# A change to a kernel

A Trainium2 kernel in raw Bass for eight cores. Each change is traced through the code before it is run; then its result is given, and at the end why.

## The inputs

From the reference program:

~~~python
D_MODEL = 4096
BATCH = 1
SEQ = 256
DEPTH = 2
CHUNK = 64
N_META = 16
EPS = 1e-6
NEG_INF = -1e30
A_HEADS = 32
A_KV_HEADS = 4
HEAD_DIM = 64
A_WIDTH = A_HEADS * HEAD_DIM
KV_WIDTH = A_KV_HEADS * HEAD_DIM
WINDOW = 128
WINDOW_CHUNKS = WINDOW // CHUNK
POOL_WINDOWS = (2, 4, 8, 16)
B_GROUPS = len(POOL_WINDOWS)
B_WIDTH = D_MODEL - A_WIDTH
B_GROUP_WIDTH = B_WIDTH // B_GROUPS
C_WIDTH = D_MODEL
CONV_WIDTH = 31
REL_BUCKETS = 32
REL_MAX_DIST = 128
N_EVEN = (DEPTH + 1) // 2
N_ODD = DEPTH // 2
AB_IN = A_WIDTH + 2 * KV_WIDTH + A_WIDTH + B_WIDTH + B_WIDTH
AB_SPLITS = (A_WIDTH, A_WIDTH + KV_WIDTH, A_WIDTH + 2 * KV_WIDTH,
             2 * A_WIDTH + 2 * KV_WIDTH, 2 * A_WIDTH + 2 * KV_WIDTH + B_WIDTH)
C_IN = 3 * C_WIDTH
kernel_name = "hybrid_swa_pool_conformer_trunk"
_drawn_inputs = setup_inputs
def setup_inputs(seed: int = 0) -> dict:
    key = jax.random.key(seed)
    ks = jax.random.split(key, 20)
    f32 = jnp.float32
    nrm = lambda k, shape, s: jax.random.normal(k, shape, f32) * s
    return {
        "x": nrm(ks[0], (BATCH, SEQ, D_MODEL), 1.0),
        "meta_tokens": nrm(ks[1], (N_META, D_MODEL), 1.0),
        "norm_g": 1.0 + nrm(ks[2], (DEPTH, D_MODEL), 0.02),
        "final_norm_g": 1.0 + nrm(ks[3], (D_MODEL,), 0.02),
        "rel_bias": nrm(ks[4], (REL_BUCKETS, A_HEADS), 0.5),
        "w_in_ab": nrm(ks[5], (N_EVEN, D_MODEL, AB_IN), D_MODEL ** -0.5),
        "attn_sinks": nrm(ks[6], (N_EVEN, A_HEADS), 0.5),
        "w_pool": nrm(ks[7], (N_EVEN, B_GROUPS, B_GROUP_WIDTH, B_GROUP_WIDTH), B_GROUP_WIDTH ** -0.5),
        "pool_scale": 1.0 + nrm(ks[8], (N_EVEN, B_WIDTH), 0.05),
        "w_out_ab": nrm(ks[9], (N_EVEN, A_WIDTH + B_WIDTH, D_MODEL), (A_WIDTH + B_WIDTH) ** -0.5),
        "w_in_c": nrm(ks[10], (N_ODD, D_MODEL, C_IN), D_MODEL ** -0.5),
        "dw_w": nrm(ks[11], (N_ODD, CONV_WIDTH, C_WIDTH), CONV_WIDTH ** -0.5),
        "dw_b": nrm(ks[12], (N_ODD, C_WIDTH), 0.02),
        "ln_g": 1.0 + nrm(ks[13], (N_ODD, C_WIDTH), 0.02),
        "ln_b": nrm(ks[14], (N_ODD, C_WIDTH), 0.02),
        "w_out_c": nrm(ks[15], (N_ODD, C_WIDTH, D_MODEL), C_WIDTH ** -0.5),
    }
def setup_inputs(seed=0):
    import zlib
    import numpy as np
    out = dict(_drawn_inputs(seed))
    spreads = {}
    factors = {'norm_g': 3.877,
     'final_norm_g': 8.048,
     'attn_sinks': 64.0,
     'pool_scale': 3.112,
     'dw_b': 4.754,
     'ln_g': 38.569,
     'ln_b': 37.122}
    for name, (base, spread) in spreads.items():
        noise = np.random.default_rng([zlib.crc32(name.encode()), seed]).standard_normal(out[name].shape)
        drawn = base * np.exp(spread * noise) if base else spread * noise
        out[name] = __import__('jax').numpy.asarray(drawn.astype(out[name].dtype))
    for name, factor in factors.items():
        out[name] = (out[name] * factor).astype(out[name].dtype)
    return out
~~~

## The kernel

This version passes the check below. Parts that the changes do not touch are left out, as marked.

~~~python
from contextlib import ExitStack
import math
import numpy as np
import concourse.bass as bass
from concourse import mybir
F32 = mybir.dt.float32
ALU = mybir.AluOpType
ACT = mybir.ActivationFunctionType
AX = mybir.AxisListType
P = 128
D = 4096
KB = D // P
CORES = 8
META, SEQ, CHUNK = 16, 256, 64
OUT = SEQ // CORES
OWN = 2 * OUT
LEAD = 16
HEADS, KV, HD = 32, 4, 64
SCALE = HD ** -0.5
TAPS = 31
POOL_W = (2, 4, 8, 16)
EPS = 1e-6
NEG = -1e30
BUCKETS = 32
SEG = (160, 32, META)
SEG_AT = (0, 160, 192)
KEYS = sum(SEG)
OWN_AT = SEG[0] - OWN
HN0 = OWN_AT - LEAD
HN = LEAD + OWN
OH_AT = (0, SEG[0] + OWN - 1, SEG[0] + SEG[1] + 2 * (OWN - 1))
OHS = KEYS + 3 * (OWN - 1)
PAIRS = HEADS // 2
BIAS_KEYS = 32
BIAS_BANKS = math.ceil(KEYS / BIAS_KEYS)
BGROUP = P // BUCKETS
ROUNDS = 4
RPAIRS = PAIRS // ROUNDS
RING = 12
CH = 2048
STRIP = 512
UNITS = [("q", 2, 16), ("kv", 1, 8), ("u", 2, 16), ("ga", 2, 16), ("pool", 2, 2), ("gb", 2, 16), ("out0", 4, 16),
         ("glu", 8, 16), ("gc", 2, 32), ("out1", 2, 32)]
NCH = {_n: _w for _n, _k, _w in UNITS}
CHUNKS = sum(_k * _w for _n, _k, _w in UNITS)
COLS = {}
NCOL = 0
for _n, _k in (("g0", KB), ("mask", KEYS), ("inv", 4 * OWN), ("sink", PAIRS), ("g1", KB), ("lng", KB), ("lnb", KB),
               ("dwb", KB), ("pscale", KB // 2), ("dww", KB * TAPS)):
    COLS[_n] = NCOL
    NCOL += _k
EARLY = COLS["g1"]
MATS = ("ident", "same_own", "own_to_out", "same_out")
KV_AFTER = (("q", 0, 12), ("q", 1, 0), ("q", 1, 4), ("q", 1, 8), ("q", 1, 12), ("u", 0, 0), ("u", 0, 4), ("u", 0, 7))
def streamed():
    order = []
    for name, k, n in UNITS:
        for i in range(k):
            for j in range(n if name != "kv" else 0):
                order.append((name, i, j))
                if (name, i, j) in KV_AFTER:
                    order.append(("kv", 0, KV_AFTER.index((name, i, j))))
    return order
PLACE = {chunk: c for c, chunk in enumerate(streamed())}
def place(name, k, j):
    return PLACE[name, k, j]
ROW = 4
SINGLE = 4
def transfers():
    out, c = [], 0
    while c < CHUNKS:
        n = 1 if c + ROW > CHUNKS - SINGLE else ROW
        out.append((c, n))
        c += n
    return out
LANDED = {}
_count = [0] * RING
for _c, _n in transfers():
    _count[_c % RING] += 16
    LANDED.update({_c + _i: (_c % RING, _count[_c % RING]) for _i in range(_n)})
def end(name, k):
    return place(name, k, NCH[name] - 1) + 1
def build(nc, wstream, xt, cols_in, oh_in, relb_in, mats_in, gf_in, out):
    with ExitStack() as ctx:
        def sb(name, shape):
            return ctx.enter_context(nc.sbuf_tensor(name, shape, F32))
        def sem(name):
            return ctx.enter_context(nc.semaphore(name))
# ... lines 89 to 94 left out
        h = sb("h", [P, 4, STRIP])
        own_store = sb("own", [P, KB * HN])
        hown = own_store[:, :].rearrange("p (k t) -> p k t", k=KB)
        h1T = own_store[:, 0:KB * OWN].rearrange("p (k t) -> p k t", k=KB)
        pa = sb("pool_sum_a", [P, 8, HN])
        pb = sb("pool_sum_b", [P, 8, HN])
# ... lines 101 to 111 left out
        lg = sb("logits", [P, RPAIRS, KEYS])
        pt = sb("probs_t", [P, 2, STRIP])
        sga = q_store
        small = sb("small", [P, 8, RPAIRS])
# ... lines 116 to 127 left out
        def carve(n, start=None):
            nonlocal at
            at = at if start is None else start
            at += n
            assert at <= 10752
            return work[:, at - n:at]
        xT = carve(KB * KEYS, 0).rearrange("p (k t) -> p k t", k=KB)
        sq = carve(2 * 4 * KEYS).rearrange("p (s k t) -> p s k t", s=2, k=4)
        sq_sum = carve(8 * KEYS).rearrange("p (g t) -> p g t", g=8)
        ya = carve(2 * STRIP, 0).rearrange("p (n c) -> p n c", n=2)
# ... lines 138 to 142 left out
        dT = carve(2 * STRIP).rearrange("p (n b c) -> p n b c", n=2, b=4)
        yb = carve(2 * STRIP).rearrange("p (n c) -> p n c", n=2)
# ... lines 145 to 152 left out
        ps = ctx.enter_context(nc.psum_tensor("ps", [P, 8, STRIP], F32))
        def col(name, i=0, n=1):
            return cols[:, COLS[name] + i:COLS[name] + i + n]
        def mat(name):
            return mats[:, MATS.index(name), :]
        def blocks(name, k0, n, t):
            return col(name, k0, n).unsqueeze(2).broadcast_to([P, n, t])
        raw_full = [sem(f"raw_full{s}") for s in range(RING)]
        chunks_used = sem("chunks_used")
# ... lines 162 to 184 left out
        q_copied = sem("q_copied")
        q_turned = sem("q_turned")
        qT_ready = sem("qT_ready")
        kT_ready = sem("kT_ready")
        v_ready = sem("v_ready")
        s_done = sem("scores_done")
        s_out = sem("scores_out")
# ... lines 192 to 195 left out
        pt_ready = sem("probs_t_ready")
        pv_done = sem("pv_done")
        ya_out = sem("attention_out")
        d_copied = sem("pooled_u_copied")
        d_turned = sem("pooled_u_turned")
        dT_ready = sem("pooled_u_t_ready")
        gate_a = sem("gate_a_ready")
        gate_b = sem("gate_b_ready")
        ya_ready = sem("ya_ready")
        yb_ready = sem("yb_ready")
        y_turned = sem("y_turned")
# ... lines 207 to 236 left out
        def _(sp):
            for g in range(8):
                sp.dma_start(xT[:, 4 * g:4 * g + 4, :], xt[:, 4 * g:4 * g + 4, :]).then_inc(x_loaded[g], 16)
            for c, n in transfers():
                if c + n > RING:
                    sp.wait_ge(chunks_used, c + n - RING)
                sp.dma_start(raw[:, c % RING:c % RING + n, :].rearrange("p n w -> p (n w)"),
                             wstream[:, c:c + n, :].rearrange("p n w -> p (n w)")).then_inc(raw_full[c % RING], 16)
            for m in range(2):
                sp.wait_ge(out_ready[m], 1)
                sp.dma_start(out[:, m, :], gf[:, m, :]).then_inc(out_done, 16)
            sp.wait_ge(out_done, 32)
        @block.gpsimd
        def _(pool):
            nc.gpsimd.memset(relb[:, :, :], 0.0).then_inc(relb_clear, 1)
            nc.gpsimd.memset(ones[:, :], 1.0).then_inc(ones_set, 1)
        @block.tensor
        def _(pe):
            def landed(c):
                slot, count = LANDED[c]
                pe.wait_ge(raw_full[slot], count)
            def unit(name, k, bank, stationary, free=None, hooks=(), ready=(), onto=None):
                hooks, ready = dict(hooks), dict(ready)
                n = NCH[name]
                strips = 4 if n == KB else 2
                rows = P // strips
                per = CH // (STRIP * strips)
                k_blocks = n * per
                for j in range(n):
                    for task in hooks.get(j, ()):
                        task()
                    if j == 0 and free:
                        pe.wait_ge(*free)
                    if j == 0 and onto is not None:
                        nc.tensor.matmul(ps[:, bank, :], mat("ident"), onto, start=True, stop=False)
                    if j in ready:
                        pe.wait_ge(*ready[j])
                    c = place(name, k, j)
                    landed(c)
                    for kk in range(per):
                        kb = per * j + kk
                        for s in range(strips):
                            w = raw[:, c % RING, STRIP * (strips * kk + s):STRIP * (strips * kk + s + 1)]
                            mm = nc.tensor.matmul(ps[rows * s:rows * s + rows, bank, :], stationary(kb, s), w,
                                                  start=kb == 0 and onto is None, stop=kb == k_blocks - 1)
                    mm.then_inc(chunks_used, 1)
            def input_squares():
                pe.wait_ge(ones_set, 1)
                for g in range(8):
                    pe.wait_ge(sq_added, g + 1)
                    mm = nc.tensor.matmul(ps[:, 4, 0:KEYS], ones[:, :], sq_sum[:, g, :], start=g == 0, stop=g == 7)
                mm.then_inc(sq_summed, 1)
                pe.wait_ge(mats_in_s, 16)
                for kb in range(KB):
                    rows, at_ = slice(64 * (kb // 4 % 2), 64 * (kb // 4 % 2) + 64), P * (kb % 4)
                    mm = nc.tensor.matmul(ps[rows, kb // 8, at_:at_ + P], xT[:, kb, OWN_AT:OWN_AT + OWN],
                                          mat("ident"), start=True, stop=True)
                mm.then_inc(h_turned0, 1)
            def bias_product(t):
                def task():
                    pe.wait_ge(tables_in, 16 * (1 + BGROUP))
                    if t >= 3:
                        pe.wait_ge(bias_out, t - 2)
                    for k in range(BIAS_KEYS * t, min(BIAS_KEYS * t + BIAS_KEYS, KEYS), BGROUP):
                        s = max(i for i in range(3) if k >= SEG_AT[i])
                        o = OH_AT[s] + SEG[s] - 1 - (k - SEG_AT[s])
                        at_ = PAIRS * (k - BIAS_KEYS * t)
                        for half in range(2):
                            mm = nc.tensor.matmul(ps[64 * half:64 * half + 64, 5 + t % 3, at_:at_ + BGROUP * PAIRS],
                                                  oh[:, o:o + OWN], relb[:, half, :], start=True, stop=True)
                    mm.then_inc(bias_mm, 1)
                return task
            def turn(bank, src, done, *waits):
                def task():
                    for s, n in waits:
                        pe.wait_ge(s, n)
                    for b in range(4):
                        tr = nc.tensor.transpose(ps[:, bank, P * b:P * b + P], src[:, P * b:P * b + P], mat("ident"))
                    tr.then_inc(done, 1)
                return task
            def scores(r, *waits):
                def task():
                    pe.wait_ge(qT_ready, r // 2 + 1)
                    for s, n in waits:
                        pe.wait_ge(s, n)
                    for par in range(2):
                        rows = slice(64 * par, 64 * par + 64)
                        for b in range(2):
                            for half in range(2):
                                mm = nc.tensor.matmul(
                                    ps[64 * half:64 * half + 64, 4 + par, KEYS * b:KEYS * b + KEYS],
                                    qT[rows, r // 2, 2 * (r % 2) + b, OWN * half:OWN * half + OWN],
                                    kT[rows, 2 * (r // 2) + half, :], start=True, stop=True)
                    mm.then_inc(s_done, 1)
                return task
            def probs_turn(r, *waits):
                def task():
                    pe.wait_ge(exp_done, r + 1)
                    for s, n in waits:
                        pe.wait_ge(s, n)
                    for e in range(RPAIRS):
                        nc.tensor.transpose(ps[:, 6, P * e:P * e + P], lg[:, e, 0:P], mat("ident"))
                        tr = nc.tensor.transpose(ps[0:KEYS - P, 7, P * e:P * e + P], lg[:, e, P:KEYS], mat("ident"))
                    tr.then_inc(p_turned, 1)
                return task
            def weighted_values(r):
                def task():
                    pe.wait_ge(pt_ready, r + 1)
                    pe.wait_ge(s_out, r + 1)
                    for e in range(RPAIRS):
                        par, b = e // 2, e % 2
                        for half in range(2):
                            o = ps[64 * half:64 * half + 64, 4, HD * (2 * b + par):HD * (2 * b + par) + HD]
                            lhs = slice(P * e + OWN * half, P * e + OWN * half + OWN)
                            kv = slice(HD * (2 * (r // 2) + half), HD * (2 * (r // 2) + half) + HD)
                            nc.tensor.matmul(o, pt[:, 0, lhs], v[:, 0, kv], start=True, stop=False)
                            mm = nc.tensor.matmul(o, pt[0:KEYS - P, 1, lhs], v[0:KEYS - P, 1, kv],
                                                  start=False, stop=True)
                    mm.then_inc(pv_done, 1)
                return task
            def keys_values(j):
                def task():
                    if j == 0:
                        pe.wait_ge(win_ready, KB)
                        pe.wait_ge(bias_out, BIAS_BANKS)
                    c = place("kv", 0, j)
                    landed(c)
                    for kk in range(4):
                        kb = 4 * j + kk
                        w = raw[:, c % RING, STRIP * kk:STRIP * kk + STRIP]
                        first, last = kb == 0, kb == KB - 1
                        for b in range(2):
                            nc.tensor.matmul(ps[:, 4 + b, 0:KEYS], w[:, P * b:P * b + P], xT[:, kb, :],
                                             start=first, stop=last)
                        nc.tensor.matmul(ps[:, 6, 0:KV * HD], xT[:, kb, 0:P], w[:, KV * HD:], start=first, stop=last)
                        mm = nc.tensor.matmul(ps[0:KEYS - P, 7, 0:KV * HD], xT[:, kb, P:KEYS], w[:, KV * HD:],
                                              start=first, stop=last)
                    mm.then_inc(chunks_used, 1)
                return task
            def hidden_sums():
                pe.wait_ge(h_squared, 4)
                nc.tensor.matmul(ps[:, 4, 0:4], mat("same_own"), ssq[:, :], start=True, stop=True)
                nc.tensor.matmul(ps[:, 4, 4:8], mat("own_to_out"), ssq[:, :], start=True, stop=True)\
                    .then_inc(rms1_mm, 1)
            def channel_sums(src, bank, ready, n, done):
                def task():
                    pe.wait_ge(ready, n)
                    for kb in range(KB):
                        mm = nc.tensor.matmul(ps[:, bank, 0:OUT], ones[:, :], src[:, kb, :],
                                              start=kb == 0, stop=kb == KB - 1)
                    mm.then_inc(done, 1)
                return task
            def spread_gain():
                pe.wait_ge(gf_in_s, 16)
                pe.wait_ge(centred, 1)
                pe.wait_ge(var_ready, 3)
                for m in range(2):
                    mm = nc.tensor.matmul(ps[:, 4 + m, :], gf_rows[:, 0:P],
                                          gf_rows[:, P + STRIP * m:P + STRIP * m + STRIP], start=True, stop=True)
                mm.then_inc(gf_mm, 1)
            input_squares()
            def own(kb, s):
                return hown[:, kb, LEAD:HN]
            def kv_hooks(name, k):
                return {j + 1: [keys_values(i)] for i, (n, m, j) in enumerate(KV_AFTER) if (n, m) == (name, k)}
            unit("q", 0, 0, own, free=(h_in, 1), ready={j: (hn_ready, 2 * j + 2) for j in range(16)},
                 hooks=kv_hooks("q", 0) | {1 + 3 * t // 2: [bias_product(t)] for t in range(BIAS_BANKS)})
            unit("q", 1, 1, own, free=(h_in, 2), hooks=kv_hooks("q", 1) | {
                2: [turn(2, q[:, 0, :], q_turned, (q_copied, 1), (h_in, 3))]})
            unit("u", 0, 2, lambda kb, s: hp0[:, s, kb, :], free=(qT_ready, 1), ready={0: (pooled, 8)},
                 hooks=kv_hooks("u", 0) | {
                10: [turn(6, q[:, 1, :], q_turned, (q_copied, 2), (v_ready, 1)), scores(0, (kT_ready, 1))],
                15: [probs_turn(0, (qT_ready, 2))]})
            unit("u", 1, 3, lambda kb, s: hp1[:, s, kb, :], free=(h_in, 4), ready={0: (pooled, 16)}, hooks={
                1: [weighted_values(0)], 3: [scores(1, (ya_out, 1))], 8: [probs_turn(1, (pt_ready, 1))],
                11: [weighted_values(1)], 13: [turn(5, d[:, 0, :], d_turned, (d_copied, 1), (s_out, 2))]})
            unit("ga", 0, 0, own, hooks={
                2: [scores(2, (ya_out, 2), (dT_ready, 1))], 7: [probs_turn(2, (pt_ready, 2))],
                10: [weighted_values(2)], 12: [turn(5, d[:, 1, :], d_turned, (d_copied, 2), (s_out, 3))]})
            unit("ga", 1, 1, own, hooks={
                2: [scores(3, (ya_out, 3), (dT_ready, 2))], 7: [probs_turn(3, (pt_ready, 3))],
                10: [weighted_values(3)]})
            for n in range(2):
                unit("pool", n, 2 + n, lambda kb, s: dT[:, n, kb, OWN * s:OWN * s + OWN], free=(d_copied, n + 1))
            unit("gb", 0, 0, own, free=(gate_a, 1), hooks={
                4: [turn(6, ya[:, 0, :], y_turned, (ya_ready, 1), (pt_ready, 4))],
                8: [turn(7, ya[:, 1, :], y_turned, (ya_ready, 2))]})
            unit("gb", 1, 1, own, free=(gate_a, 2), hooks={
                6: [turn(4, yb[:, 0, :], y_turned, (yb_ready, 1), (ya_out, 4))]})
            for n in range(4):
                unit("out0", n, (2 + n) % 4, lambda kb, s: yT[:, kb, :],
                     free=((yb_ready, 1), (yb_ready, 2), (gate_b, 1), (gate_b, 2))[n],
                     ready={0: (yT_ready, 3), 12: (yT_ready, 4)} if n == 0 else (),
                     hooks={4: [turn(5, yb[:, 1, :], y_turned, (yb_ready, 2))] if n == 0 else
                            [turn(6 + (n - 1) % 2, h[:, n - 1, :], h_turned, (h_ready, n),
                                  (yT_ready if n < 3 else h1T_ready, (1, 2, 1)[n - 1]))]})
            def h1(kb, s):
                return h1T[:, kb, :]
            for n in range(4):
                hooks_v = {4: [turn(5, u[:, (n - 1) % 2, :], u_turned, (u_ready, n),
                                    (uT_ready, n - 1) if n > 1 else (yT_ready, 4))]} if n else \
                    {2: [hidden_sums], 4: [turn(7, h[:, 3, :], h_turned, (h_ready, 4), (h1T_ready, 2))]}
                unit("glu", 2 * n, (2 + 2 * n) % 4, h1, free=(h_ready, 1 + 2 * n) if n < 2 else (u_ready, n - 1),
                     hooks=hooks_v, ready={0: (h1T_ready, 3), 12: (h1T_ready, 4)} if n == 0 else ())
                unit("glu", 2 * n + 1, (3 + 2 * n) % 4, h1,
                     free=(h_ready, 2 + 2 * n) if n < 2 else (sig_done, n - 1))
            def h1_out(kb, s):
                return h1T[:, kb, OWN - OUT:OWN]
            unit("gc", 0, 2, h1_out, free=(u_ready, 3), hooks={
                3: [turn(5, u[:, 1, :], u_turned, (u_ready, 4), (uT_ready, 3))],
                16: [channel_sums(y, 4, conv_done, 4, ln_mean_mm)],
                24: [channel_sums(sqc, 5, ln_squared, 1, ln_var_mm)]})
            unit("gc", 1, 3, h1_out, free=(sig_done, 3), hooks={
                6: [turn(6, sgc[:, 0, :], c_turned, (gate_c, 1))], 12: [spread_gain]})
            def yc(kb, s):
                return ycT[:, kb, :]
            pe.wait_ge(h1q_ready, 1)
            unit("out1", 0, 0, yc, free=(u_ready, 4), onto=h1q[:, 0, :], ready={0: (yc_ready, 1), 16: (yc_ready, 2)}, hooks={
                4: [turn(7, sgc[:, 1, :], c_turned, (gate_c, 2))]})
            unit("out1", 1, 1, yc, free=(sig_done, 4), onto=h1q[:, 1, :])
            pe.wait_ge(h2_squared, 2)
            pe.wait_ge(gf_ready, 1)
# ... lines 459 to 461 left out
        def _(dve):
            steps = 0
            def after(ins):
                nonlocal steps
                steps += 1
                ins.then_inc(dve_step, 1)
                return steps
            def variance(src, r):
                nc.vector.tensor_scalar(r[:, 0, :], src, 1.0 / D, EPS, ALU.mult, ALU.add).then_inc(var_ready, 1)
            def inverse_root(k, r):
                var, t, root = r[:, 0, :], r[:, 1, :], r[:, 2, :]
                dve.wait_ge(root_ready, k)
                n = after(nc.vector.reciprocal(root, root))
                dve.wait_ge(dve_step, n)
                n = after(nc.vector.tensor_tensor(t, root, root, ALU.mult))
                dve.wait_ge(dve_step, n)
                n = after(nc.vector.scalar_tensor_tensor(t, t, -0.5, var, ALU.mult, ALU.mult))
                dve.wait_ge(dve_step, n)
                return nc.vector.scalar_tensor_tensor(root, t, 1.5, root, ALU.add, ALU.mult)
            def bias_masked(t):
                k0, k1 = BIAS_KEYS * t, min(BIAS_KEYS * t + BIAS_KEYS, KEYS)
                n = k1 - k0
                dve.wait_ge(bias_mm, t + 1)
                nc.vector.tensor_tensor(
                    bias[:, :, k0:k1], ps[:, 5 + t % 3, 0:PAIRS * n].rearrange("p (k j) -> p j k", j=PAIRS),
                    col("mask", k0, n).unsqueeze(1).broadcast_to([P, PAIRS, n]), ALU.add).then_inc(bias_out, 1)
            def pool_tokens(n):
                for k0 in range(0, KB, 8):
                    src = hown[:, k0:k0 + 8, :]
                    a, w = src, 1
                    for f in range(2):
                        while w < POOL_W[2 * n + f]:
                            b = pb if a is pa else pa
                            i = after(nc.vector.tensor_tensor(b[:, :, 2 * w - 1:], a[:, :, 2 * w - 1:],
                                                              a[:, :, w - 1:HN - w], ALU.add))
                            dve.wait_ge(dve_step, i)
                            a, w = b, 2 * w
                        inv = col("inv", OWN * (2 * n + f), OWN).unsqueeze(1).broadcast_to([P, 8, OWN])
                        dst = hp[n][:, f, k0:k0 + 8, :]
                        i = after(nc.vector.tensor_tensor(dst, a[:, :, LEAD:], inv, ALU.mult))
                        dve.wait_ge(dve_step, i)
                        nc.vector.tensor_tensor(dst, dst, src[:, :, LEAD:], ALU.subtract).then_inc(pooled, 1)
            def softmax_max(r):
                n, b0 = r // 2, 2 * (r % 2)
                tab = bias[:, 8 * n:8 * n + 8, :].rearrange("p (a b) k -> p a b k", a=2)[:, :, b0:b0 + 2, :]
                sink = col("sink", 8 * n, 8).rearrange("p (a b) -> p a b", a=2)[:, :, b0:b0 + 2]
                def two(x):
                    return x.rearrange("p (a b) -> p a b", a=2)
                dve.wait_ge(s_done, r + 1)
                nc.vector.scalar_tensor_tensor(
                    lg[:, :, :].rearrange("p (a b) k -> p a (b k)", a=2), ps[:, 4:6, 0:2 * KEYS], SCALE,
                    tab.rearrange("p a b k -> p a (b k)"), ALU.mult, ALU.add).then_inc(s_out, 1)
                dve.wait_ge(s_out, r + 1)
                i = after(nc.vector.tensor_reduce(mx, lg[:, :, :], AX.X, ALU.max))
                dve.wait_ge(dve_step, i)
                i = after(nc.vector.tensor_tensor(two(mx), two(mx), sink, ALU.max))
                dve.wait_ge(dve_step, i)
                nc.vector.tensor_scalar(nm, mx, -1.0, None, ALU.mult).then_inc(nm_ready, 1)
                dve.wait_ge(nm_ready, r + 1)
                nc.vector.tensor_tensor(two(sd), two(nm), sink, ALU.add).then_inc(sd_ready, 1)
            def softmax_sum(r):
                dve.wait_ge(exp_done, r + 1)
                i = after(nc.vector.tensor_tensor(tot, sm, es, ALU.add))
                dve.wait_ge(dve_step, i)
                return after(nc.vector.reciprocal(rec, tot))
            def attention_out(r, i):
                dve.wait_ge(pv_done, r + 1)
                dve.wait_ge(dve_step, i)
                o = 256 * (r % 2)
                nc.vector.tensor_tensor(
                    ya[:, r // 2, o:o + 256].rearrange("p (b a c) -> p b a c", b=2, a=2),
                    ps[:, 4, 0:256].rearrange("p (b a c) -> p b a c", b=2, a=2),
                    rec.rearrange("p (a b) -> p b a", a=2).unsqueeze(3).broadcast_to([P, 2, 2, HD]),
                    ALU.mult).then_inc(ya_out, 1)
            def turned(bank):
                return ps[:, bank, :].rearrange("p (b f t) -> p f b t", b=4, f=2)
            def by_strip(x, k0):
                return x[:, k0:k0 + 8, :].rearrange("p (f b) t -> p f b t", f=2)
            def scaled(name, k0):
                return by_strip(blocks(name, k0, 8, OWN), 0)
            for g in range(8):
                dve.wait_ge(sq_ready, g + 1)
                nc.vector.tensor_reduce(sq_sum[:, g, :], sq[:, g % 2, :, :].rearrange("p k t -> p t k"), AX.X, ALU.add)\
                    .then_inc(sq_added, 1)
            dve.wait_ge(sq_summed, 1)
            variance(ps[:, 4, 0:KEYS], root0)
            i = after(inverse_root(1, root0))
            dve.wait_ge(dve_step, i)
            dve.wait_ge(cols_in_s, 16)
            rstd0 = root0[:, 2, :]
            for kb in range(KB):
                nc.vector.scalar_tensor_tensor(hown[:, kb, :], xT[:, kb, HN0:HN0 + HN], col("g0", kb),
                                               rstd0[:, HN0:HN0 + HN], ALU.mult, ALU.mult).then_inc(hn_ready, 1)
            dve.wait_ge(h_turned0, 1)
            for kb in range(KB):
                dve.wait_ge(hn_ready, kb + 1)
                nc.vector.scalar_tensor_tensor(xT[:, kb, :], xT[:, kb, :], col("g0", kb), rstd0, ALU.mult, ALU.mult)\
                    .then_inc(win_ready, 1)
            for t in range(BIAS_BANKS):
                bias_masked(t)
            pool_tokens(0)
            dve.wait_ge(chunks_used, end("kv", 0))
            for kv in range(KV):
                src = ps[64 * (kv % 2):64 * (kv % 2) + 64, 4 + kv // 2, 0:KEYS]
                for half in range(2):
                    ins = nc.vector.tensor_copy(kT[64 * half:64 * half + 64, kv, :], src)
            ins.then_inc(kT_ready, 1)
            dve.wait_ge(bias_out, BIAS_BANKS)
            for r in range(ROUNDS):
                softmax_max(r)
                i = softmax_sum(r)
                if r == 0:
                    pool_tokens(1)
                attention_out(r, i)
            for n in range(2):
                dve.wait_ge(gate_a, n + 1)
                dve.wait_ge(ya_out, 4)
                nc.vector.tensor_tensor(ya[:, n, :], ya[:, n, :], sga[:, n, :], ALU.mult).then_inc(ya_ready, 1)
            for n in range(2):
                dve.wait_ge(y_turned, n + 1)
                nc.vector.tensor_copy(by_strip(yT, 8 * n), turned(6 + n)).then_inc(yT_ready, 1)
            for n in range(2):
                dve.wait_ge(gate_b, n + 1)
                nc.vector.tensor_tensor(yb[:, n, :], ps[:, 2 + n, :], sga[:, n, :], ALU.mult).then_inc(yb_ready, 1)
                dve.wait_ge(y_turned, n + 3)
                dve.wait_ge(late_in, 16)
                nc.vector.tensor_tensor(by_strip(yT, 16 + 8 * n), turned(4 + n), scaled("pscale", 8 * n), ALU.mult)\
                    .then_inc(yT_ready, 1)
            def hidden(n):
                dve.wait_ge(chunks_used, end("out0", n))
                nc.vector.tensor_tensor(h[:, n, :], ps[:, (2 + n) % 4, :], h[:, n, :], ALU.add).then_inc(h_ready, 1)
            def hidden_t(n):
                dve.wait_ge(h_turned, n + 1)
                nc.vector.tensor_tensor(by_strip(h1T, 8 * n), turned(6 + n % 2), scaled("g1", 8 * n), ALU.mult)\
                    .then_inc(h1T_ready, 1)
            for n in range(4):
                hidden(n)
                if n < 3:
                    hidden_t(n)
            dve.wait_ge(rms1_mm, 1)
            i = after(nc.vector.tensor_reduce(ssum[:, :], ps[:, 4, 0:8].rearrange("p (v n) -> p v n", v=2), AX.X,
                                              ALU.add))
# ... lines 604 to 608 left out
            for s in range(4):
                ins = nc.vector.tensor_copy(h1q[OUT * s:OUT * s + OUT, :, :],
                                            h[64 * (s % 2) + OUT:64 * (s % 2) + OWN, s // 2::2, :])
            ins.then_inc(h1q_ready, 1)
            def glu(n):
                dve.wait_ge(sig_done, n + 1)
                dve.wait_ge(rstd1_ready, 1)
                nc.vector.scalar_tensor_tensor(u[:, n % 2, :], ps[:, (2 + 2 * n) % 4, :], root1[:, 2, 0:1], sg[:, n % 2, :],
                                               ALU.mult, ALU.mult).then_inc(u_ready, 1)
            def convolve(n):
                dve.wait_ge(uT_ready, n + 1)
                for f in range(2):
                    k0 = 8 * n + 4 * f
                    first = uT[:, n % 2, 4 * f:4 * f + 4, OWN - OUT - TAPS + 1:OWN]
                    windows = bass.AP(first.tensor, first.offset, [first.ap[0], first.ap[1], (1, OUT), (1, TAPS)])
                    taps = col("dww", TAPS * k0, 4 * TAPS).rearrange("p (k s) -> p k s", k=4).unsqueeze(2)
                    i = after(nc.vector.tensor_tensor(prod, windows, taps.broadcast_to([P, 4, OUT, TAPS]), ALU.mult))
                    dve.wait_ge(dve_step, i)
                    i = after(nc.vector.tensor_reduce(y[:, k0:k0 + 4, :], prod, AX.X, ALU.add))
                    dve.wait_ge(dve_step, i)
                yn = y[:, 8 * n:8 * n + 8, :]
                nc.vector.tensor_tensor(yn, yn, blocks("dwb", 8 * n, 8, OUT), ALU.add).then_inc(conv_done, 1)
            for n in range(4):
                glu(n)
                convolve(n)
            def tokens(row):
                return row.unsqueeze(1).broadcast_to([P, KB, OUT])
            dve.wait_ge(ln_mean_mm, 1)
            i = after(nc.vector.tensor_scalar(mu[:, :], ps[:, 4, 0:OUT], 1.0 / D, None, ALU.mult))
# ... lines 638 to 644 left out
            dve.wait_ge(dve_step, i)
            i = after(nc.vector.tensor_tensor(y, y, blocks("lng", 0, KB, OUT), ALU.mult))
            dve.wait_ge(dve_step, i)
            nc.vector.tensor_tensor(y, y, blocks("lnb", 0, KB, OUT), ALU.add).then_inc(ln_scaled, 1)
            dve.wait_ge(ln_silu, 1)
            for m in range(2):
# ... lines 651 to 666 left out
        def _(act):
            def copy(dst, src, done):
                nc.scalar.activation(dst, src, ACT.Copy).then_inc(done, 1)
            def root(k, r):
                act.wait_ge(var_ready, k)
                nc.scalar.activation(r[:, 2, :], r[:, 0, :], ACT.Sqrt).then_inc(root_ready, 1)
# ... lines 673 to 677 left out
            act.dma_start(mats[:, :, :], mats_in).then_inc(mats_in_s, 16)
            act.dma_start(cols[:, 0:EARLY], cols_in[:, 0:EARLY]).then_inc(cols_in_s, 16)
            for g in range(8):
                act.wait_ge(x_loaded[g], 16)
                if g >= 2:
                    act.wait_ge(sq_added, g - 1)
                nc.scalar.activation(sq[:, g % 2, :, :], xT[:, 4 * g:4 * g + 4, :], ACT.Square).then_inc(sq_ready, 1)
            root(1, root0)
            act.dma_start(cols[:, EARLY:], cols_in[:, EARLY:]).then_inc(late_in, 16)
            act.wait_ge(h_turned0, 1)
            for n in range(4):
                copy(h[:, n, :], ps[:, n, :], h_in)
            def q_copy(n):
                act.wait_ge(chunks_used, end("q", n))
                copy(q[:, n, :], ps[:, n, :], q_copied)
            def q_t(n):
                act.wait_ge(q_turned, n + 1)
                copy(qT[:, n, :, :].rearrange("p b c -> p (b c)"), ps[:, (2, 6)[n], :], qT_ready)
            q_copy(0)
            q_t(0)
            q_copy(1)
            act.wait_ge(chunks_used, end("kv", 0))
            nc.scalar.activation(v[0:KEYS - P, 1, :], ps[0:KEYS - P, 7, 0:KV * HD], ACT.Copy)
            copy(v[:, 0, :], ps[:, 6, 0:KV * HD], v_ready)
            q_t(1)
            def exps(r):
                act.wait_ge(nm_ready, r + 1)
                for e in range(RPAIRS):
                    nc.scalar.activation(lg[:, e, :], lg[:, e, :], ACT.Exp, bias=nm[:, e:e + 1],
                                         accum_out=sm[:, e:e + 1])
                act.wait_ge(sd_ready, r + 1)
                nc.scalar.activation(es, sd, ACT.Exp).then_inc(exp_done, 1)
            def probs_t(r):
                act.wait_ge(p_turned, r + 1)
                nc.scalar.activation(pt[0:KEYS - P, 1, :], ps[0:KEYS - P, 7, :], ACT.Copy)
                copy(pt[:, 0, :], ps[:, 6, :], pt_ready)
            def d_copy(n):
                act.wait_ge(chunks_used, end("u", n))
                copy(d[:, n, :], ps[:, 2 + n, :], d_copied)
            def d_t(n):
                act.wait_ge(d_turned, n + 1)
                copy(dT[:, n, :, :].rearrange("p b c -> p (b c)"), ps[:, 5, :], dT_ready)
            def gate_silu(name, n, bank, done):
                act.wait_ge(chunks_used, end(name, n))
                nc.scalar.activation(sga[:, n, :], ps[:, bank, :], ACT.Silu).then_inc(done, 1)
            exps(0)
            probs_t(0)
            for n in range(2):
                d_copy(n)
                exps(n + 1)
                probs_t(n + 1)
                d_t(n)
            gate_silu("ga", 0, 0, gate_a)
            exps(3)
            probs_t(3)
            gate_silu("ga", 1, 1, gate_a)
            act.wait_ge(s_out, ROUNDS)
            act.dma_start(gf_rows, gf_in).then_inc(gf_in_s, 16)
            for n in range(2):
                act.wait_ge(ya_ready, 2)
                gate_silu("gb", n, n, gate_b)
            for n in range(4):
                act.wait_ge(h_ready, n + 1)
                if n:
                    act.wait_ge(h_squared, n)
                nc.scalar.activation(sqh, h[:, n, :], ACT.Square, accum_out=ssq[:, n:n + 1]).then_inc(h_squared, 1)
            root(2, root1)
            act.wait_ge(rstd1_ready, 1)
            for n in range(4):
                act.wait_ge(chunks_used, end("glu", 2 * n + 1))
                if n >= 2:
                    act.wait_ge(u_ready, n - 1)
                nc.scalar.activation(sg[:, n % 2, :], ps[:, (3 + 2 * n) % 4, :], ACT.Sigmoid, scale=root1[:, 2, 0:1])\
                    .then_inc(sig_done, 1)
                act.wait_ge(u_turned, n + 1)
                if n >= 2:
                    act.wait_ge(conv_done, n - 1)
                copy(uT[:, n % 2, :, :].rearrange("p (f b) t -> p f b t", f=2),
                     ps[:, 5, :].rearrange("p (b f t) -> p f b t", b=4, f=2), uT_ready)
            act.wait_ge(centred, 1)
# ... lines 758 to 761 left out
            for m in range(2):
                act.wait_ge(chunks_used, end("gc", m))
                nc.scalar.activation(sgc[:, m, :], ps[:, 2 + m, :], ACT.Silu, scale=root1[:, 2, 1:2]).then_inc(gate_c, 1)
            act.wait_ge(gf_mm, 1)
            copy(gf[:, :, :], ps[:, 4:6, :], gf_ready)
            for m in range(2):
                act.wait_ge(chunks_used, end("out1", m))
                if m:
                    nc.scalar.activation(warm[:, :], ones[:, 0:1], ACT.Sqrt)
# ... lines 771 to 776 left out
def buckets(rel):
    n = np.abs(rel)
    nf = np.maximum(n, 1).astype(np.float32)
    large = 8 + (np.log(nf / np.float32(8)) / np.float32(math.log(16.0)) * np.float32(8)).astype(np.int32)
    return np.where(rel > 0, 16, 0) + np.where(n < 8, n, np.minimum(large, 15))
def core_tables(core):
    q0 = META + OUT * core - OUT
    seg0 = (q0 + OWN - SEG[0], q0 + OWN if core % 2 == 0 else q0 + OWN - SEG[0] - SEG[1], 0)
    keys = np.concatenate([np.arange(a, a + n) for a, n in zip(seg0, SEG)])
    queries = q0 + np.arange(OWN)
    chunk_q, chunk_k = (queries - META) // CHUNK, (keys - META) // CHUNK
    band = (keys[None] >= META) & (queries[:, None] >= META) & (chunk_k[None] <= chunk_q[:, None]) \
        & (chunk_k[None] >= chunk_q[:, None] - 1)
    seen = np.where(np.arange(KEYS)[None] >= SEG_AT[2], True, band)
    mask = np.where(seen, 0.0, NEG).astype(np.float32)
    rel = np.concatenate([a + n - 1 - np.arange(n + OWN - 1) - q0 for a, n in zip(seg0, SEG)])
    wide = np.concatenate([np.full(BGROUP, -1), buckets(rel)])
    onehot = np.concatenate([wide[None, BGROUP - j:BGROUP - j + OHS] == np.arange(BUCKETS)[:, None]
# ... lines 795 to 797 left out
def kernel(**inputs):
    import concourse.bacc as bacc
    from concourse.bass_utils import run_bass_kernel_spmd
    a = {k: np.asarray(v) for k, v in inputs.items()}
    w_ab, w_c = a["w_in_ab"][0], a["w_in_c"][0]
    def two(w, n):
        cut = w.reshape(w.shape[0] // 256, 2, P, n, 1024)
        return cut.transpose(3, 0, 2, 1, 4).reshape(-1, P, CH)
    def four(w):
        return w.reshape(KB, P, 2, CH).transpose(2, 0, 1, 3).reshape(-1, P, CH)
    kv = w_ab[:, 2048:2560].reshape(8, 4, P, STRIP).transpose(0, 2, 1, 3).reshape(8, P, CH)
    wp = a["w_pool"][0]
    glu = np.stack([w_c[:, :D].reshape(D, 4, 1024), w_c[:, D:2 * D].reshape(D, 4, 1024)], 2).reshape(D, 2 * D)
    parts = {"q": two(w_ab[:, 0:2048], 2), "kv": kv, "u": two(w_ab[:, 4608:6656], 2), "ga": two(w_ab[:, 2560:4608], 2),
             "pool": np.concatenate([two(np.concatenate([wp[2 * n], wp[2 * n + 1]], 1), 1) for n in range(2)]),
             "gb": two(w_ab[:, 6656:8704], 2), "out0": two(a["w_out_ab"][0], 4), "glu": two(glu, 8),
             "gc": four(w_c[:, 2 * D:]), "out1": four(a["w_out_c"][0])}
    wstream = np.stack([parts[name][NCH[name] * k + j] for name, k, j in streamed()], 1)
    def chan(v):
        return v.reshape(-1, P).T
# ... lines 818 to 840 left out
    aps = {k: nc.dram_tensor(k, v.shape, F32, kind="ExternalInput").ap() for k, v in in_maps[0].items()}
    out = nc.dram_tensor("out_t", (P, 2, STRIP), F32, kind="ExternalOutput").ap()
# ... lines 843 to 845 left out
    parts = [np.asarray(r.results[c]["out_t"]).reshape(4, OUT, 2, STRIP).transpose(1, 2, 0, 3).reshape(OUT, D)
             for c in range(CORES)]
    return np.concatenate(parts, 0).reshape(1, SEQ, D)
~~~

## The check

Each version is built for the chip and then run in the instruction-level simulator with its race detector on. The run must end, and the outputs must be finite and agree with the reference within bounds. A version can fail by a data race, a semaphore race, a deadlock, NaN or inf, wrong values, a read of memory that it has not written, or a refusal by the build. The simulator fills memory that was never written with NaN and refuses most reads of bytes that still belong to an earlier tile.

## Change 1, to the kernel above

~~~diff
--- before.py
+++ after.py
@@ -39,10 +39,12 @@
 RING = 12
 CH = 2048
 STRIP = 512
-UNITS = [("q", 2, 16), ("kv", 1, 8), ("u", 2, 16), ("ga", 2, 16), ("pool", 2, 2), ("gb", 2, 16), ("out0", 4, 16),
-         ("glu", 8, 16), ("gc", 2, 32), ("out1", 2, 32)]
-NCH = {_n: _w for _n, _k, _w in UNITS}
-CHUNKS = sum(_k * _w for _n, _k, _w in UNITS)
+UNITS = {"q": (2, 16), "kv": (1, 8), "u": (2, 16), "ga": (2, 16), "pool": (2, 2), "gb": (2, 16), "out0": (4, 16),
+         "glu": (8, 16), "gc": (2, 32), "out1": (2, 32)}
+STAGES = ([("q", 0), ("q", 1), ("u", 0), ("ga", 0), ("ga", 1), ("u", 1), ("gb", 0), ("pool", 0), ("pool", 1), ("gb", 1)]
+          + [(name, k) for name in ("out0", "glu", "gc", "out1") for k in range(UNITS[name][0])])
+NCH = {name: n for name, (_, n) in UNITS.items()}
+CHUNKS = sum(k * n for k, n in UNITS.values())
 COLS = {}
 NCOL = 0
 for _n, _k in (("g0", KB), ("mask", KEYS), ("inv", 4 * OWN), ("sink", PAIRS), ("g1", KB), ("lng", KB), ("lnb", KB),
@@ -51,15 +53,14 @@
     NCOL += _k
 EARLY = COLS["g1"]
 MATS = ("ident", "same_own", "own_to_out", "same_out")
-KV_AFTER = (("q", 0, 12), ("q", 1, 0), ("q", 1, 4), ("q", 1, 8), ("q", 1, 12), ("u", 0, 0), ("u", 0, 4), ("u", 0, 7))
+KV_AFTER = (("q", 1, 3), ("q", 1, 9), ("q", 1, 14), ("u", 0, 5), ("u", 0, 11), ("ga", 0, 1), ("ga", 0, 6), ("ga", 0, 10))
 def streamed():
     order = []
-    for name, k, n in UNITS:
-        for i in range(k):
-            for j in range(n if name != "kv" else 0):
-                order.append((name, i, j))
-                if (name, i, j) in KV_AFTER:
-                    order.append(("kv", 0, KV_AFTER.index((name, i, j))))
+    for name, k in STAGES:
+        for j in range(NCH[name]):
+            order.append((name, k, j))
+            if (name, k, j) in KV_AFTER:
+                order.append(("kv", 0, KV_AFTER.index((name, k, j))))
     return order
 PLACE = {chunk: c for c, chunk in enumerate(streamed())}
 def place(name, k, j):
@@ -400,29 +401,29 @@
             def kv_hooks(name, k):
                 return {j + 1: [keys_values(i)] for i, (n, m, j) in enumerate(KV_AFTER) if (n, m) == (name, k)}
             unit("q", 0, 0, own, free=(h_in, 1), ready={j: (hn_ready, 2 * j + 2) for j in range(16)},
-                 hooks=kv_hooks("q", 0) | {1 + 3 * t // 2: [bias_product(t)] for t in range(BIAS_BANKS)})
+                 hooks={2 + 2 * t: [bias_product(t)] for t in range(BIAS_BANKS)})
             unit("q", 1, 1, own, free=(h_in, 2), hooks=kv_hooks("q", 1) | {
                 2: [turn(2, q[:, 0, :], q_turned, (q_copied, 1), (h_in, 3))]})
             unit("u", 0, 2, lambda kb, s: hp0[:, s, kb, :], free=(qT_ready, 1), ready={0: (pooled, 8)},
-                 hooks=kv_hooks("u", 0) | {
-                10: [turn(6, q[:, 1, :], q_turned, (q_copied, 2), (v_ready, 1)), scores(0, (kT_ready, 1))],
-                15: [probs_turn(0, (qT_ready, 2))]})
+                 hooks=kv_hooks("u", 0))
+            unit("ga", 0, 0, own, hooks=kv_hooks("ga", 0) | {
+                13: [turn(6, q[:, 1, :], q_turned, (q_copied, 2), (v_ready, 1)), scores(0, (kT_ready, 1))]})
+            unit("ga", 1, 1, own, hooks={
+                1: [probs_turn(0, (qT_ready, 2))], 4: [weighted_values(0)], 6: [scores(1, (ya_out, 1))],
+                10: [probs_turn(1, (pt_ready, 1))], 13: [weighted_values(1)], 15: [scores(2, (ya_out, 2))]})
             unit("u", 1, 3, lambda kb, s: hp1[:, s, kb, :], free=(h_in, 4), ready={0: (pooled, 16)}, hooks={
-                1: [weighted_values(0)], 3: [scores(1, (ya_out, 1))], 8: [probs_turn(1, (pt_ready, 1))],
-                11: [weighted_values(1)], 13: [turn(5, d[:, 0, :], d_turned, (d_copied, 1), (s_out, 2))]})
-            unit("ga", 0, 0, own, hooks={
-                2: [scores(2, (ya_out, 2), (dT_ready, 1))], 7: [probs_turn(2, (pt_ready, 2))],
-                10: [weighted_values(2)], 12: [turn(5, d[:, 1, :], d_turned, (d_copied, 2), (s_out, 3))]})
-            unit("ga", 1, 1, own, hooks={
-                2: [scores(3, (ya_out, 3), (dT_ready, 2))], 7: [probs_turn(3, (pt_ready, 3))],
-                10: [weighted_values(3)]})
+                3: [probs_turn(2, (pt_ready, 2))], 6: [weighted_values(2)], 8: [scores(3, (ya_out, 3))],
+                10: [turn(5, d[:, 0, :], d_turned, (d_copied, 1), (s_out, 4))],
+                12: [probs_turn(3, (pt_ready, 3))], 15: [weighted_values(3)]})
+            unit("gb", 0, 0, own, free=(gate_a, 1), hooks={
+                1: [turn(5, d[:, 1, :], d_turned, (d_copied, 2), (dT_ready, 1))],
+                5: [turn(6, ya[:, 0, :], y_turned, (ya_ready, 1), (pt_ready, 4))],
+                9: [turn(7, ya[:, 1, :], y_turned, (ya_ready, 2))]})
             for n in range(2):
-                unit("pool", n, 2 + n, lambda kb, s: dT[:, n, kb, OWN * s:OWN * s + OWN], free=(d_copied, n + 1))
-            unit("gb", 0, 0, own, free=(gate_a, 1), hooks={
-                4: [turn(6, ya[:, 0, :], y_turned, (ya_ready, 1), (pt_ready, 4))],
-                8: [turn(7, ya[:, 1, :], y_turned, (ya_ready, 2))]})
+                unit("pool", n, 2 + n, lambda kb, s: dT[:, n, kb, OWN * s:OWN * s + OWN], free=(d_copied, n + 1),
+                     ready={0: (dT_ready, n + 1)})
             unit("gb", 1, 1, own, free=(gate_a, 2), hooks={
-                6: [turn(4, yb[:, 0, :], y_turned, (yb_ready, 1), (ya_out, 4))]})
+                8: [turn(4, yb[:, 0, :], y_turned, (yb_ready, 1), (ya_out, 4))]})
             for n in range(4):
                 unit("out0", n, (2 + n) % 4, lambda kb, s: yT[:, kb, :],
                      free=((yb_ready, 1), (yb_ready, 2), (gate_b, 1), (gate_b, 2))[n],
@@ -485,8 +486,8 @@
                 nc.vector.tensor_tensor(
                     bias[:, :, k0:k1], ps[:, 5 + t % 3, 0:PAIRS * n].rearrange("p (k j) -> p j k", j=PAIRS),
                     col("mask", k0, n).unsqueeze(1).broadcast_to([P, PAIRS, n]), ALU.add).then_inc(bias_out, 1)
-            def pool_tokens(n):
-                for k0 in range(0, KB, 8):
+            def pool_tokens(n, *parts):
+                for k0 in parts:
                     src = hown[:, k0:k0 + 8, :]
                     a, w = src, 1
                     for f in range(2):
@@ -559,7 +560,7 @@
                     .then_inc(win_ready, 1)
             for t in range(BIAS_BANKS):
                 bias_masked(t)
-            pool_tokens(0)
+            pool_tokens(0, 0, 8, 16, 24)
             dve.wait_ge(chunks_used, end("kv", 0))
             for kv in range(KV):
                 src = ps[64 * (kv % 2):64 * (kv % 2) + 64, 4 + kv // 2, 0:KEYS]
@@ -569,10 +570,11 @@
             dve.wait_ge(bias_out, BIAS_BANKS)
             for r in range(ROUNDS):
                 softmax_max(r)
-                i = softmax_sum(r)
-                if r == 0:
-                    pool_tokens(1)
-                attention_out(r, i)
+                if r < 2:
+                    pool_tokens(1, 16 * r)
+                attention_out(r, softmax_sum(r))
+                if r < 2:
+                    pool_tokens(1, 16 * r + 8)
             for n in range(2):
                 dve.wait_ge(gate_a, n + 1)
                 dve.wait_ge(ya_out, 4)
@@ -582,6 +584,7 @@
                 nc.vector.tensor_copy(by_strip(yT, 8 * n), turned(6 + n)).then_inc(yT_ready, 1)
             for n in range(2):
                 dve.wait_ge(gate_b, n + 1)
+                dve.wait_ge(chunks_used, end("pool", n))
                 nc.vector.tensor_tensor(yb[:, n, :], ps[:, 2 + n, :], sga[:, n, :], ALU.mult).then_inc(yb_ready, 1)
                 dve.wait_ge(y_turned, n + 3)
                 dve.wait_ge(late_in, 16)
@@ -693,9 +696,16 @@
             def q_t(n):
                 act.wait_ge(q_turned, n + 1)
                 copy(qT[:, n, :, :].rearrange("p b c -> p (b c)"), ps[:, (2, 6)[n], :], qT_ready)
+            def d_copy(n):
+                act.wait_ge(chunks_used, end("u", n))
+                copy(d[:, n, :], ps[:, 2 + n, :], d_copied)
+            def d_t(n):
+                act.wait_ge(d_turned, n + 1)
+                copy(dT[:, n, :, :].rearrange("p b c -> p (b c)"), ps[:, 5, :], dT_ready)
             q_copy(0)
             q_t(0)
             q_copy(1)
+            d_copy(0)
             act.wait_ge(chunks_used, end("kv", 0))
             nc.scalar.activation(v[0:KEYS - P, 1, :], ps[0:KEYS - P, 7, 0:KV * HD], ACT.Copy)
             copy(v[:, 0, :], ps[:, 6, 0:KV * HD], v_ready)
@@ -711,26 +721,21 @@
                 act.wait_ge(p_turned, r + 1)
                 nc.scalar.activation(pt[0:KEYS - P, 1, :], ps[0:KEYS - P, 7, :], ACT.Copy)
                 copy(pt[:, 0, :], ps[:, 6, :], pt_ready)
-            def d_copy(n):
-                act.wait_ge(chunks_used, end("u", n))
-                copy(d[:, n, :], ps[:, 2 + n, :], d_copied)
-            def d_t(n):
-                act.wait_ge(d_turned, n + 1)
-                copy(dT[:, n, :, :].rearrange("p b c -> p (b c)"), ps[:, 5, :], dT_ready)
             def gate_silu(name, n, bank, done):
                 act.wait_ge(chunks_used, end(name, n))
                 nc.scalar.activation(sga[:, n, :], ps[:, bank, :], ACT.Silu).then_inc(done, 1)
-            exps(0)
-            probs_t(0)
-            for n in range(2):
-                d_copy(n)
-                exps(n + 1)
-                probs_t(n + 1)
-                d_t(n)
             gate_silu("ga", 0, 0, gate_a)
+            for r in range(2):
+                exps(r)
+                probs_t(r)
+            gate_silu("ga", 1, 1, gate_a)
+            exps(2)
+            probs_t(2)
             exps(3)
+            d_t(0)
             probs_t(3)
-            gate_silu("ga", 1, 1, gate_a)
+            d_copy(1)
+            d_t(1)
             act.wait_ge(s_out, ROUNDS)
             act.dma_start(gf_rows, gf_in).then_inc(gf_in_s, 16)
             for n in range(2):
~~~

### Trace

1. The hunks in order.
 - `UNITS` becomes a dict, and `STAGES` gives the order q0, q1, u0, ga0, ga1, u1, gb0, pool0, pool1, gb1, then the rest. `NCH`, `CHUNKS` and `streamed()` follow it.
 - `KV_AFTER` moves the eight kv chunks to q1, u0 and ga0 (banks 4-7, `xT`, `raw`).
 - The PE units and hooks are reordered (banks 0-7). Pool units gain `ready` on `dT_ready`.
 - `pool_tokens` takes parts. DVE runs four parts of `hp1` inside rounds 0 and 1.
 - The `yb` product gains a wait on `end("pool", n)`.
 - ACT: `d_copy(0)` goes before the kv wait. ga0's Silu goes before `exps(0)`, ga1's before `exps(2)`. `d_t(0)` falls between `exps(3)` and `probs_t(3)`.

2. Does the stream still match PE consumption? `CHUNKS` = 32+8+32+32+4+32+64+128+64+64 = 460, as before. kv chunk 0 is streamed after ("q",1,3) and its hook key is 4, before chunk 4. Chunk 2 follows ("q",1,14) with key 15, the last trip. u0 gives 6 and 12; ga0 gives 2, 7 and 11. No key collides with q1's 2 or ga0's 13. `kernel` packs from `streamed()` and `NCH`, and `end` uses `PLACE`, so counts agree. The four-chunk transfers wait on `c + n - RING`, and PE consumes in stream order, so the ring advances.

3. Bias banks: `2 + 2 * t` for t = 0..6 gives hooks 2..14, within q0. t = 3 at j = 8 waits `bias_out` 1; DVE reaches it after `hn_ready` 32 and `h_turned0`, neither of which waits for q0. `keys_values(0)` waits `win_ready` 32 and `bias_out` 7, so banks 5-7 are read out. Bank 4's variance read precedes `win_ready` in DVE's FIFO.

4. Is there a cycle around the late kv end? ACT's `d_copy(0)` waits for end of u0. u0 needs `qT_ready` 1 (ACT did `q_t(0)` earlier) and `pooled` 8, which four parts times two f supply before DVE waits for kv. ACT then waits kv end (ga0 j = 11) and copies v. PE at ga0 j = 13 waits `q_copied` 2, `v_ready` 1, `kT_ready` 1; none of these needs later PE work. Closed.

5. Banks 0 and 1 for ga have no `free`. Bank 0: PE already waited `qT_ready` 1 at u0, after `q_copy(0)` in ACT. Bank 1: `q_copied` 2 is waited at ga0 hook 13, before ga1. Bank 3 for u1 waits `h_in` 4.

6. `sga = q_store` is now written earlier. If q occupies those bytes, ga0's Silu follows end of ga0, and both q turns (q1 j = 2, ga0 j = 13) are earlier in PE order, which the Trainium skill gives as completion order for matmuls. Closed by `act.wait_ge(chunks_used, end(name, n))`.

7. Rounds 0 and 1 in ga1. j = 1 `probs_turn(0)`: `exp_done` 1 comes after ga0's Silu, and `qT_ready` 2 empties bank 6. j = 4 `weighted_values(0)`; j = 6 `scores(1)` waits `ya_out` 1. DVE does `softmax_max(0)`, part 0, the sum, attention 0, part 8, then `softmax_max(1)`. j = 10 turns round 1, j = 13 uses it, j = 15 waits `ya_out` 2. ACT's ga1 Silu comes after `probs_t(1)`, so it blocks nothing needed before ga1 ends.

8. Is `lg` or `pt` overwritten too soon? `scores(r+1)` always follows `probs_turn(r)` on PE (6 after 1, 15 after 10, u1 8 after 3), and DVE writes `lg` after `s_done`. `probs_turn(r+1)` follows `weighted_values(r)`, so ACT's `pt` write is ordered. `rec` uses the step returned by `softmax_sum(r)`, waited inside `attention_out`.

9. u1 needs `pooled` 16: parts 0, 8, 16, 24 give eight more increments. The last follows attention 1, whose `pv_done` 2 comes from ga1 j = 13, before u1. DVE then runs `softmax_max(2)` on scores issued at ga1 j = 15. ACT's `exps(2)` needs no PE work past ga1's end.

10. Rest of u1: `scores(3)` at 8 waits `ya_out` 3, from weighted 2 at 6. The d0 turn at 10 waits `s_out` 4, so bank 5 is free. ACT: `exps(3)`, `d_t(0)`, `probs_t(3)` meets turns 10 and then 12 in that order. Weighted 3 at 15 waits `pt_ready` 4. `d_copy(1)` then follows u1. gb0 j = 1 turns d1 after `dT_ready` 1. No cycle.

11. gb0 and pool. gb0 j = 5 waits `pt_ready` 4 for bank 6; j = 9 needs `ya_ready` 2, from `gate_a` 2 and `ya_out` 4. Pool n waits `dT_ready` n + 1, and banks 2 and 3 wait `d_copied`. `gate_b` 1 no longer implies pool 0; the new `dve.wait_ge(chunks_used, end("pool", n))` restores that. gb1 j = 8 needs `yb_ready` 1, from gb0 and pool 0, both earlier. ACT's gb0 Silu overwrites `sga` only after `ya_ready` 2. `out0`'s turn into bank 5 follows PE's `dT_ready` 2 wait at pool 1.

12. Overlay in `work`: `ya` sits in carved space that restarts at 0, over `xT`, which kv now reads up to ga0 j = 11. `ya` is written after DVE's kv wait and `dT` after ACT's kv wait. `d[:, 0, :]` is written before that wait, while PE still reads `xT`. Where `d` lies is left out. The same is true of `yT`, whose first half is now written before the pool units read `dT`. No printed line puts either over live bytes, so this remains a risk without a finding.

13. Operands: no new instruction form appears. ACT and DVE read PSUM in fp32, and GpSimd is not involved. The closing PSUM waits cover each pair of engines per bank.

14. Forecast: the printed semaphores close every moved access. The riskiest is the early `d_copy(0)`: its PSUM side is closed by `act.wait_ge(chunks_used, end("u", n))`, while its destination's placement is unseen. The expected result is a pass, with a data race through that overlay as the main alternative.

Verdict before the run: it passes the check (chance of passing: 64 in 100).

### Result

The version passed the check. It also gave the right result on a Trainium2 chip.

## Why change 1 passed

A near version deadlocked:

~~~text
DeadlockException: Deadlock detected!
simulate(): machine quiescent with 16 timeline(s) still parked — deadlock:
  Core 0: ACT is stuck at I-3861 (Activation, kernel.py:775): chunks_used (Sem112) is 459 and must be >= 460. Everything found on this core that adds to it has run; PE I-3232 (Matmult, kernel.py:281) is the last in program order.
  Core 0: PL is stuck at
~~~

From that version to this one:

~~~diff
--- before.py
+++ after.py
@@ -54,5 +54,5 @@
 EARLY = COLS["g1"]
 MATS = ("ident", "same_own", "own_to_out", "same_out")
-KV_AFTER = (("q", 1, 3), ("q", 1, 9), ("q", 1, 15), ("u", 0, 5), ("u", 0, 11), ("ga", 0, 1), ("ga", 0, 6), ("ga", 0, 10))
+KV_AFTER = (("q", 1, 3), ("q", 1, 9), ("q", 1, 14), ("u", 0, 5), ("u", 0, 11), ("ga", 0, 1), ("ga", 0, 6), ("ga", 0, 10))
 def streamed():
     order = []
~~~

The easiest place to break was the join between `KV_AFTER` and the PE hooks. `kv_hooks` files each kv chunk under key `j + 1`, and `unit` runs hooks only through `for task in hooks.get(j, ())` with `j` in `range(n)`. For q, `NCH` is 16, so a key must be at most 15. The entry `("q", 1, 14)` gives key 15, the last trip, so `keys_values(2)` runs there and reaches `mm.then_inc(chunks_used, 1)`.

The near version had `("q", 1, 15)`. Its key is 16, which no trip reads, so kv chunk 2 is streamed and never consumed. The stream holds 460 chunks, and each consumed chunk adds one to `chunks_used`. That makes 459, as the message says: `chunks_used (Sem112) is 459 and must be >= 460`, with everything found on that core that adds to it already run. ACT stood at the last `end("out1", m)`. Earlier waits on `chunks_used` could be met one trip late, because later chunks made up the count, so the run stopped only at the end.

In this version every entry has a live key: 4, 10, 15 in q1; 6, 12 in u0; 2, 7, 11 in ga0. The unit totals also give 460.

The trace in hindsight. The forecast was right. Step 2 decided it: it recounted 460 and tested that key 15 is q1's last trip and that no key collides.

Step 6 is incomplete rather than wrong: for the q bytes its conclusion holds. Steps 6 and 12 rested on left-out placements (`q_store`, `d`, `yT`); the clean detector run settles those overlay doubts for the simulator, and the correct chip run agrees in that run.

To carry over. When streamed chunks are consumed by tasks keyed to loop trips, check that every derived key (here `j + 1`) lies inside the unit's range and that the consumed total equals the streamed total.
